# A change to a kernel

A Trainium2 kernel in Tile. Each change is traced through the code before it is run; then its result is given, and at the end why.

## The inputs

From the reference program:

~~~python
D_MODEL = 1024
BATCH = 1
SEQ = 256
DEPTH = 2
F32 = jnp.float32
CTX_LEN = 256
GRID_W = 64
N_EVEN = (DEPTH + 1) // 2
N_ODD = DEPTH // 2
N_MOD = 6
NORM_EPS = 1e-6
ML_HEADS = 4
ML_DH = 128
ML_W = ML_HEADS * ML_DH
ML_CHUNK = 64
AT_HEADS = 8
AT_KV = 2
AT_G = AT_HEADS // AT_KV
AT_DH = 64
AT_W = AT_HEADS * AT_DH
AT_KVW = AT_KV * AT_DH
Q_BLOCK = 128
ROPE_THETA = 10000.0
ROPE_NF = AT_DH // 4
EV_SPLITS = (ML_W, 2 * ML_W, 3 * ML_W, 4 * ML_W, 4 * ML_W + 4 * ML_HEADS,
             4 * ML_W + 4 * ML_HEADS + AT_W, 4 * ML_W + 4 * ML_HEADS + AT_W + AT_KVW)
EV_IN = 4 * ML_W + 4 * ML_HEADS + AT_W + 2 * AT_KVW
EV_MIX = ML_W + AT_W
S5_W = 512
S5_GSIZE = 16
S5_GROUPS = S5_W // S5_GSIZE
S5_N = 64
S5_CHUNK = 128
SSD_HEADS = 8
SSD_P = 64
SSD_W = SSD_HEADS * SSD_P
SSD_G = 2
SSD_N = 128
SSD_CONV = 3
SSD_CHUNK = 128
SSD_CONV_CH = SSD_W + 2 * SSD_G * SSD_N
OD_SPLITS = (S5_W, S5_W + SSD_W, S5_W + SSD_W + SSD_CONV_CH)
OD_MIX = S5_W + SSD_W
MOE_GROUPS = 4
~~~

The reference program's inputs, by name, type and shape:

~~~text
x: float32 [1, 256, 1024]
c: float32 [1, 1024]
ctx: float32 [1, 256, 1024]
c_ctx: float32 [1024]
ada_w: float32 [2, 1024, 6144]
ada_b: float32 [2, 6144]
norm_mix: float32 [2, 1024]
norm_ffn: float32 [2, 1024]
ev_w_in: float32 [1, 1024, 2832]
ev_w_out: float32 [1, 1024, 1024]
ml_gate_b: float32 [1, 16]
ml_norm: float32 [1, 512]
at_q_norm: float32 [1, 64]
at_k_norm: float32 [1, 64]
od_w_in: float32 [1, 1024, 2064]
od_w_out: float32 [1, 1024, 1024]
s5_a_re: float32 [1, 2, 32, 64]
s5_a_im: float32 [1, 2, 32, 64]
s5_log_dt: float32 [1, 2, 32]
s5_b_re: float32 [1, 2, 32, 64, 16]
s5_b_im: float32 [1, 2, 32, 64, 16]
s5_c_re: float32 [1, 2, 32, 16, 64]
s5_c_im: float32 [1, 2, 32, 16, 64]
s5_d: float32 [1, 512]
s5_glu_w: float32 [1, 512, 512]
s5_glu_b: float32 [1, 512]
ssd_conv_w: float32 [1, 3, 1024]
ssd_conv_b: float32 [1, 1024]
ssd_dt_bias: float32 [1, 2, 8]
ssd_a_log: float32 [1, 2, 8]
ssd_d: float32 [1, 8]
ssd_norm: float32 [1, 512]
moe_gr_w: float32 [2, 1024, 4]
moe_gr_b: float32 [2, 4]
moe_er_w: float32 [2, 1024, 16]
moe_er_b: float32 [2, 16]
moe_w_gate: float32 [2, 16, 1024, 512]
moe_w_up: float32 [2, 16, 1024, 512]
moe_w_down: float32 [2, 16, 512, 1024]
~~~

## The kernel

This version passes the check below. Parts that the changes do not touch are left out, as marked.

~~~python
import math
from itertools import chain, cycle
from contextlib import ExitStack, contextmanager
import concourse.bass as bass
import concourse.tile as tile
from concourse import mybir
from concourse._compat import with_exitstack
from concourse.bass import ds
F32 = mybir.dt.float32
F32R = mybir.dt.float32r
BF = mybir.dt.bfloat16
I32 = mybir.dt.int32
# ... lines 13 to 17 left out
DRAM = bass.MemoryType.DRAM
D = 1024
KD = 8
T = 512
NT = 4
EPS = 1e-6
NEG = -1.0e30
class Net:
    def __init__(self, ctx, tc, a):
        self.tc, self.nc, self.a = tc, tc.nc, a
        self.n, self.shsc, self.md, self.mcol, self.bgw, self.pools = 0, {}, {}, {}, iter(()), []
        ctx.enter_context(tc.manual_schedule(engines={mybir.EngineType.SP}))
        self.const = ctx.enter_context(tc.tile_pool(name="const", bufs=1))
        self.dr = ctx.enter_context(tc.tile_pool(name="dr", bufs=1, space=DRAM))
    @contextmanager
    def sub(self, name, **sb):
        with self.tc.tile_pool(name=name, bufs=1, reuse_waits="tile") as p:
            self.pools.append((p, sb))
            yield
            self.pools.pop()
    @contextmanager
    def phase(self, name, ps, **sb):
        with self.tc.tile_pool(name=name + "s", bufs=2, reuse_waits="tile") as self.sm, self.sub(name, **sb), \
                self.tc.tile_pool(name=name + "p", bufs=1, space=PSUM, reuse_waits="tile") as self.pp:
            self.npb = ps
            yield
    def nm(self, s):
        self.n += 1
        return f"{s}_{self.n}"
    def t(self, tag, shape, dt=F32):
        p, sb = next(x for x in reversed(self.pools) if tag in x[1])
        if isinstance(sb[tag], str):
            return self.t(sb[tag], shape, dt)
        if not isinstance(sb[tag], int):
            return self.t(next(sb[tag]), shape, dt)
        return p.tile(list(shape), dt, name=self.nm(tag), tag=tag, bufs=sb[tag])
    def ps(self, shape=(128, 512), tag="ps", dt=F32):
        if isinstance(self.npb[tag], str):
            tag = self.npb[tag]
        return self.pp.tile(list(shape), dt, name=self.nm("ps"), tag=tag, bufs=self.npb[tag])
    def split(self, hi, lo, src, eng=None):
        self.nc.scalar.copy(hi, src)
        (eng or self.nc.vector).tensor_sub(lo, src, hi.bitcast(F32))
# ... lines 61 to 69 left out
        nc.vector.tensor_scalar(i0, v.bitcast(I32), 1, None, op0=ALU.logical_shift_right)
# ... lines 71 to 80 left out
    def setup(self):
# ... lines 82 to 89 left out
        self.ident = c.tile([128, 128], F32, name="ident")
        nc.vector.tensor_scalar(self.ident, jp, 0.0, None, op0=ALU.is_equal)
# ... lines 92 to 98 left out
    def x(self, i):
        return self.xs[i // 2][:, i % 2, :]
# ... lines 101 to 117 left out
    def ada_a(self, l):
# ... lines 119 to 135 left out
        sh = self.const.tile([128, 2, KD], F32, name=self.nm("sh"), tag="shc", bufs=2)
# ... lines 137 to 145 left out
    def ada_b(self, l):
        nc = self.nc
        self.mcol[l] = self.const.tile([128, 2, 2, KD], F32, name=self.nm("mcol"), tag="mcol", bufs=2)
        md = self.md[l] = self.dr.tile([2, 4096], F32, name=self.nm("mod"))
# ... lines 150 to 172 left out
        for _ in range(n):
# ... lines 174 to 176 left out
    def after(self, ins, *deps):
        for d in deps:
            self.tc.add_manual_dep(ins.ins, d.ins.name, mybir.DependencyInfo(mybir.DependencyClass.NoSync, mybir.DependencyReason.DATA),
                                   reason="slots")
# ... lines 181 to 207 left out
                p = self.ps(tag=("ps", "a", "b")[kp % 3])
# ... lines 209 to 224 left out
    def h1T(self, out, xT, sh, sc, chunked=False):
# ... lines 226 to 245 left out
class Even(Net):
    def even_consts(self):
# ... lines 248 to 252 left out
        self.m0, self.m1 = mk[:, 0:512], mk[:, 384:896]
# ... lines 254 to 264 left out
        for j in range(2):
            g = self.ag[:, j, :]
            gs = g.rearrange("p (r s f) -> p r s f", r=2, s=2)[:, :, ::-1, :]
# ... lines 268 to 271 left out
    def in_w(self, src, c0, c1, eng=None, lo="wl"):
        src, n = src.rearrange("(p k) f -> p k f", k=KD), c1 - c0
        return self.split_w([(lambda w, k=k: [(w, src[:, k:k + 4, c0:c1])]) for k in (0, 4)], n, ("wh", lo), eng)
    def split_w(self, loads, n, tags, eng=None, hold=()):
# ... lines 276 to 290 left out
    def attn_prep(self, ax, i, qT, kT, va):
# ... lines 292 to 303 left out
        for j, (c0, nh) in enumerate(((16, 8), (528, 2))):
            src = ax[:, c0:c0 + 64 * nh]
            dst = self.t("s2", [128, 512])[:, :64 * nh]
# ... lines 307 to 309 left out
            else:
                t = self.t("s2", [128, 512])[:, :64 * nh]
                s4 = src.rearrange("p (h r s f) -> p h r s f", r=2, s=2, f=16)
# ... lines 313 to 407 left out
    def mlstm(self, cols, nM, qT, kT, v1, hh):
# ... lines 409 to 411 left out
        for h in range(ML_H):
            W = []
# ... lines 414 to 435 left out
            for sb in range(4):
# ... lines 437 to 439 left out
                for d in range(2):
                    w, offs, _ = W[d]
# ... lines 442 to 444 left out
            for tb in range(4):
                pn = self.ps([128, 2, 129], "b")
                for d in range(2):
                    w, _, where = W[d]
# ... lines 449 to 474 left out
    def even(self, hT, bg):
# ... lines 476 to 482 left out
        for j, (c0, c1) in enumerate(((0, 262), (262, 524), (524, 784))):
            w = self.in_w(src, 2048 + c0, 2048 + c1)
            for i in range(NT):
                p = self.ps([128, c1 - c0])
                self.nat(p, hT, w, i)
                if (i + j) % 2:
                    nc.scalar.copy(ax[i][:, c0:c1], p)
                else:
                    nc.vector.tensor_copy(ax[i][:, c0:c1], p)
            self.bg(next(bg))
        for i in range(NT):
# ... lines 494 to 497 left out
        mixA = [self.t("mA", [128, 4, T], F32R) for _ in range(2)]
        self.attn(qTa, kTa, va, mixA)
        cols, nM = self.ml_gates(gp)
        qT = self.t("m8", [128, ML_H, T])
        kT = self.t("m8", [128, ML_H, T])
        for j, dst in enumerate((qT, kT)):
            for hp in range(2):
                w = self.in_w(src, 512 * j + 256 * hp, 512 * j + 256 * hp + 256)
                for h in range(2 * hp, 2 * hp + 2):
                    p = self.ps()
                    self.tra(p, hT, w, (h % 2) * 128)
                    if j:
                        nc.vector.tensor_scalar(dst[:, h, :], p, 128 ** -0.5, None, op0=ALU.mult)
                    else:
                        nc.scalar.copy(dst[:, h, :], p)
                self.bg(next(bg))
        v1 = self.t("m8", [128, NT, ML_H, 130])
        nc.gpsimd.memset(v1[:, :, :, 128:130], 1.0)
        for c in range(2):
            w = self.in_w(src, 1024 + 256 * c, 1280 + 256 * c)
            for i in range(NT):
                p = self.ps([128, 256])
# ... lines 520 to 525 stand in the diff
            w = self.in_w(src, 1536 + 256 * c, 1792 + 256 * c)
            for i in range(NT):
                p = self.ps([128, 256])
                self.nat(p, hT, w, i)
                og, h = self.t("og", [128, 256]), hh[:, i, 2 * c:2 * c + 2, :].rearrange("p h d -> p (h d)")
                nc.scalar.activation(og, p, AF.Sigmoid)
                nc.gpsimd.tensor_mul(og, og, mlg[:, 256 * c:256 * c + 256])
                nc.gpsimd.tensor_mul(h, h, og)
            self.bg(next(bg))
        mixM = [self.t("hT", [128, 4, T], F32R) for _ in range(2)]
# ... lines 536 to 538 left out
    def out_proj0(self, mix):
        wo = self.a["ev_w_out"][0]
        for ins in self.load_x():
            self.after(ins, self.lastW, self.lastP)
        ws = []
        for c, tags in enumerate((("wh", "wl"), ("wh", "wl"), ("hT", "hT"), ("m8", "m8"))):
            f = slice(256 * c, 256 * c + 256)
# ... lines 546 to 548 left out
            ws.append(self.split_w(loads, 256, tags, hold=(self.lastW, self.lastP)))
        def mm(p, i, c4):
            for k in range(KD):
                o = self.mm3(p, self.hk(mix, k, slice(i * 128, i * 128 + 128)), [z[:, k, :] for z in ws[c4]], k == 0, k == KD - 1)
            return o
        self.out_proj(mm, 0, range(NT), (self.lastP,))
    def out_proj(self, mm, l, tiles, hold):
        nc, g = self.nc, {}
        conds = sorted({0 if i < 2 else 1 for i in tiles})
        for r in conds:
            g[r] = self.bcast(self.md[l], r, 0, *hold)
        self.moe_prep(l, len(tiles), conds, hold)
        late, n = None, len(tiles)
# ... lines 562 to 566 left out
                p = self.ps([128, 256], ("ps", "a")[c4 % 2])
# ... lines 568 to 577 left out
    def layer0(self):
        with self.phase("E", dict(ps=2, a=2, b=2, o=1, d=1), wh=2, wl=2), self.sub("Eh", hT=4), \
# ... lines 580 to 588 left out
            xT = [self.t("m8", [128, 4, T]) for _ in range(2)]
# ... lines 590 to 609 left out
NE = 16
class Moe(Even):
    def moe_consts(self):
# ... lines 613 to 617 left out
        self.slot = c.tile([128, 96], F32, name="slot")
        nc.gpsimd.iota(self.slot, pattern=[[1, 96]], base=1, channel_multiplier=0, allow_small_or_imprecise_dtypes=True)
# ... lines 620 to 625 left out
    def first_max(self, v, nt):
# ... lines 627 to 634 left out
        oh = self.sm.tile([128, nt, 4], F32, name=self.nm("foh"), tag="foh", bufs=3)
        nc.vector.tensor_tensor(oh, k, km[:, :, None].to_broadcast([128, nt, 4]), op=ALU.is_equal)
        return oh, m
    def moe_prep(self, l, nt, conds, hold):
        nc = self.nc
        if l == 0:
            self.h2d = self.dr.tile([nt * 128, D], F32, name=self.nm("h2d"))
        else:
            self.hN = self.const.tile([128, nt, D], F32, name=self.nm("x"), tag="x", bufs=2)
# ... lines 644 to 663 left out
        self.lg = self.const.tile([128, nt, 20], F32, name=self.nm("lg"), tag="lg", bufs=1)
    def moe_norm(self, l, j, i, chunk, ss, last):
# ... lines 666 to 672 left out
        xT = self.t("s2", [128, 2, 128])
# ... lines 674 to 676 left out
        for k in range(2):
            kk = 2 * chunk + k
# ... lines 679 to 703 left out
    def route(self, lg, nt):
        nc, sm = self.nc, self.sm
# ... lines 706 to 710 left out
        gs = sm.tile([128, 2, nt], F32, name=self.nm("gs"), tag="gs")
# ... lines 712 to 720 left out
        w = self.const.tile([128, 2, nt], F32, name=self.nm("wj"), tag="wj", bufs=1)
# ... lines 722 to 727 left out
        self.OH = OH = []
        for oh in (oh1, oh2):
            o = sm.tile([128, nt, 16], F32, name=self.nm("OH"), tag="OH")
            nc.vector.tensor_mul(o.rearrange("p n (g i) -> p n g i", g=4), bc(ohg[:, :, :, None], 128, nt, 4, 4),
                                 bc(oh[:, :, None, :], 128, nt, 4, 4))
            OH.append(o)
        sel = sm.tile([128, nt, 16], BF, name=self.nm("sel"), tag="sel")
        nc.vector.tensor_add(sel, OH[0], OH[1])
        pr_ = self.ps([128, nt + 1, 16], "tr")
# ... lines 737 to 741 left out
        self.R1 = sm.tile([128, nt, 16], F32, name=self.nm("R1"), tag="R1", bufs=1)
        nc.vector.scalar_tensor_tensor(self.R1, pr_[:, 0:nt, :], 1.0, sel, op0=ALU.add, op1=ALU.mult)
        cm = sm.tile([128, 2], F32, name=self.nm("cm"), tag="cm")
        nc.vector.tensor_reduce(cm[:, 0:1], pr_[:, nt, :], axis=AX.X, op=ALU.max)
        ci = sm.tile([128, 1], I32, name=self.nm("ci"), tag="ci", bufs=1)
        nc.vector.tensor_copy(ci, cm[:, 0:1])
        return w, ci
    def ranks(self, nt, V=True):
        nc, sm = self.nc, self.sm
        self.V, self.rank = [], []
        for j in range(2):
            t = sm.tile([128, nt, 16], F32, name=self.nm("rt"), tag="rtmp")
            nc.vector.tensor_mul(t, self.OH[j], self.R1)
            rk = sm.tile([128, nt], F32, name=self.nm("rk"), tag="rk")
            nc.vector.tensor_reduce(rk, t, axis=AX.X, op=ALU.add)
            self.rank.append(rk)
            if V:
                v = sm.tile([128, nt, 32], BF, name=self.nm("V"), tag="V")
                nc.vector.tensor_scalar(v[:, :, 0:16], self.OH[j], self.pcol[:, j:j + 1], None, op0=ALU.mult)
                nc.vector.tensor_mul(v[:, :, 16:32], self.OH[j], self.irow[:, 0:nt, :])
                self.V.append(v)
    def slots(self, nt, C, rnd, tag=""):
        nc, sm = self.nc, self.sm
        p = self.ps([C, 32], "tr")
        for j in range(2):
            for i in range(nt):
                o = sm.tile([128, C], BF, name=self.nm("oh"), tag="ohs", bufs=4)
                nc.vector.tensor_scalar(o, self.slot[:, :C], self.rank[j][:, i:i + 1], float(-C * rnd), op0=ALU.subtract, op1=ALU.is_equal)
                nc.tensor.matmul(p, o, self.V[j][:, i, :], start=(j == 0 and i == 0), stop=(j == 1 and i == nt - 1))
        f = sm.tile([C, 4, 16], F32, name=self.nm("ixf"), tag="ixf")
        nc.vector.tensor_scalar(f[:, 0, :], p[:, 16:32], 256.0, -1.0, op0=ALU.mult, op1=ALU.add)
        nc.vector.tensor_add(f[:, 1, :], f[:, 0, :], p[:, 0:16])
        nc.vector.tensor_scalar(f[:, 2, :], f[:, 1, :], 0.0, None, op0=ALU.max)
        gi = sm.tile([C, 2, 16], I32, name=self.nm("gi"), tag="gi" + tag, bufs=1)
        nc.vector.tensor_copy(gi[:, 0, :], f[:, 2, :])
        nc.vector.tensor_scalar(gi[:, 1, :], gi[:, 0, :], 1, None, op0=ALU.logical_shift_right)
        nc.vector.tensor_scalar(f[:, 3, :], f[:, 1, :], 0.0, 65536.0, op0=ALU.is_lt, op1=ALU.mult)
        nc.vector.tensor_add(f[:, 3, :], f[:, 3, :], f[:, 1, :])
        si = sm.tile([128, 2, 16], I32, name=self.nm("si"), tag="si" + tag, bufs=1)
        for b, (n, s) in enumerate(((2, 64), (4, 32))[:1 + (C > 64)]):
            for c in range(n):
                nc.vector.tensor_scalar(si[c * s:(c + 1) * s, b, :], f[64 * b:64 * b + s, 3, :], float(n), float(c), op0=ALU.mult, op1=ALU.add)
        return gi[:, 1, :], si
    def expert_w(self, l, e, eng=None):
        nc, a = self.nc, self.a
        eng = eng or (nc.sync,)
        self.lastD = d = []
        gu = [[self.t("w", [128, 4, 512]) for _ in range(2)] for _ in range(2)]
        wd = [self.t("w", [128, 2, D]) for _ in range(2)]
        for h in range(2):
            for t, nm in zip(gu, ("moe_w_gate", "moe_w_up")):
                d.append(eng[0].dma_start(t[h], a[nm][l, ds(e, 1)].rearrange("o (p h k) f -> p (o h) k f", h=2, k=4)[:, h]))
        for h in range(2):
            eng[-1].dma_start(wd[h], a["moe_w_down"][l, ds(e, 1)].rearrange("o (h p k) f -> (o h) p k f", h=2, k=2)[h])
        return (lambda k: gu[0][k // 4][:, k % 4, :], lambda k: gu[1][k // 4][:, k % 4, :], lambda h, k: wd[h][:, k, :])
    def gather(self, gi, C):
        nc = self.nc
        xg = self.t("xg", [C, D])
        self.lastG = nc.gpsimd.indirect_dma_start(out=xg, out_offset=None, in_=self.h2d[:, :],
                                                  in_offset=bass.IndirectOffsetOnAxis(ap=gi, axis=0))
        xv = xg.rearrange("q (d b) -> q b d", b=KD)
        xT = self.t("xT", [128, KD, C])
        for q in range(2):
            p = self.ps([128, 4, C], "x")
            for k in range(4):
                nc.tensor.transpose(p[:, k, :], xv[:, 4 * q + k, :], self.ident[:C, :C])
            if q:
                nc.scalar.copy(xT[:, 4:8, :], p)
            else:
                nc.vector.tensor_copy(xT[:, 0:4, :], p)
        return xT
    def expert_up(self, xT, ws, C):
        nc = self.nc
        wg, wu, _ = ws
        P = self.ps(tag="gu")
        Q = self.ps([128, 256], "gu") if C > 64 else None
        for k in range(KD):
            for j in range(4):
                self.up = nc.tensor.matmul(P[32 * j:32 * j + 32, :], xT[:, k, 32 * (j % 2):32 * (j % 2) + 32], (wg, wu)[j // 2](k),
                                           start=(k == 0), stop=(k == KD - 1))
            for j in range(4 if C > 64 else 0):
                nc.tensor.matmul(Q[32 * j:32 * j + 32, :], xT[:, k, 64:96], (wg, wu)[j // 2](k)[:, (j % 2) * 256:(j % 2) * 256 + 256],
                                 start=(k == 0), stop=(k == KD - 1))
        act = []
        for p, n in ((P, 512), (Q, 256))[:1 + (C > 64)]:
            s = self.t("s2", [64, 512])[:, :n]
            nc.scalar.activation(s, p[0:64, :], AF.Silu)
            nc.vector.tensor_mul(s, s, p[64:128, :])
            act.append(s)
        return act
    def expert_down(self, act, ws, si, C):
        nc, wd = self.nc, ws[2]
        tr = self.ps([128, 384], "tr")
        n1 = 384 if C > 64 else 256
        for n in range(4):
            h, kk = divmod(n, 2)
            nc.tensor.transpose(tr[:, n * 64:n * 64 + 64], act[0][:, h * 256 + kk:(h + 1) * 256:2], self.ident[0:64, 0:64])
        for kk in range(2 if C > 64 else 0):
            nc.tensor.transpose(tr[:, 256 + kk * 64:320 + kk * 64], act[1][:, kk::2], self.ident[0:64, 0:64])
        aT = self.t("aT", [128, 384])
        self.lastA = nc.vector.tensor_copy(aT[:, :n1], tr[:, :n1])
        O = self.ps(tag="o")
        O2 = self.ps([128, 256], "o") if C > 64 else None
        for n in range(4):
            h, kk = divmod(n, 2)
            for j in range(4):
                hf, b = divmod(j, 2)
                nc.tensor.matmul(O[32 * j:32 * j + 32, :], aT[:, n * 64 + 32 * b:n * 64 + 32 * b + 32], wd(h, kk)[:, hf * 512:hf * 512 + 512],
                                 start=(n == 0), stop=(n == 3))
            o = 256 + kk * 64 + 32 * h
            for c in range(4 if C > 64 else 0):
                nc.tensor.matmul(O2[32 * c:32 * c + 32, :], aT[:, o:o + 32], wd(h, kk)[:, c * 256:c * 256 + 256],
                                 start=(n == 0), stop=(n == 3))
        y = self.t("y2", [128, 512])
        nc.scalar.copy(y, O)
        self.scatter(y, si[0], 512)
        if C > 64:
            y = self.t("y1", [128, 256])
            nc.vector.tensor_copy(y, O2)
            self.scatter(y, si[1], 256)
    def scatter(self, y, idx, n):
        rows = self.yd.rearrange("t (c f) -> (t c) f", f=n)
        st = self.nc.gpsimd.indirect_dma_start(out=rows, out_offset=bass.IndirectOffsetOnAxis(ap=idx, axis=0), in_=y, in_offset=None,
                                               bounds_check=rows.shape[0] - 1, oob_is_err=False)
# ... lines 866 to 961 stand in the diff
        p = self.ps([128, 2, 16], "o")
        for j in range(2):
            for i in range(nt):
                o = sm.tile([128, 2, 64], F32, name=self.nm("oh"), tag="ohc")
                nc.vector.tensor_scalar(o, self.slot[:, None, 0:64].to_broadcast([128, 2, 64]), self.rank[j][:, i:i + 1], None, op0=ALU.is_equal)
                v = sm.tile([128, 2, 16], F32, name=self.nm("vc"), tag="vc")
                nc.vector.tensor_scalar(v[:, 0, :], self.OH[j][:, i, :], self.tok1[:, i:i + 1], None, op0=ALU.mult)
                nc.vector.tensor_scalar(v[:, 1, :], self.OH[j][:, i, :], w[:, j, i:i + 1], None, op0=ALU.mult)
# ... lines 970 to 973 left out
    def pick(self, e0, nt):
        nc = self.nc
        S = []
        for j in range(nt):
            o = self.t("S", [128, 4, 64], F32R)
            nc.vector.tensor_tensor(o, self.slot[:, None, 0:64].to_broadcast([128, 4, 64]),
                                    self.R1[:, j, e0:e0 + 4, None].to_broadcast([128, 4, 64]), op=ALU.is_equal)
            S.append(o.rearrange("p e s -> p (e s)"))
        xT = self.t("xT", [128, KD, 256])
        for kp in range(KD // 2):
            p = self.ps([128, 2, 256], "x" if e0 else "acc")
            for kk in range(2):
                for j in range(nt):
                    for z in range(2):
                        nc.tensor.matmul(p[:, kk, :], self.hs[z][:, j, :].rearrange("q (d b) -> q b d", b=KD)[:, 2 * kp + kk, :], S[j],
                                         start=(j == 0 and z == 0), stop=(j == nt - 1 and z == 1))
            o = xT[:, 2 * kp:2 * kp + 2, :]
            if kp % 2:
                nc.scalar.copy(o, p)
            else:
                nc.vector.tensor_copy(o, p)
        return [xT[:, :, 64 * i:64 * i + 64] for i in range(4)]
    def expert_tr(self, act):
        nc = self.nc
        tr = self.ps([128, 256], "o")
        for n in range(4):
            h, kk = divmod(n, 2)
            self.after(nc.tensor.transpose(tr[:, n * 64:n * 64 + 64], act[0][:, h * 256 + kk:(h + 1) * 256:2], self.ident[0:64, 0:64]), self.up)
        aT = self.t("aT", [128, 256])
        nc.vector.tensor_copy(aT, tr)
        return aT
    def expert_out(self, aT, ws, e, sc):
        nc, wd = self.nc, ws[2]
        dst = self.t("D", [128, 256], F32R)
        nc.vector.tensor_scalar(dst, self.trow, sc[:, 0, e:e + 1], None, op0=ALU.is_equal)
        O = self.ps(tag="o")
        for n in range(4):
            h, kk = divmod(n, 2)
            for j in range(4):
                hf, b = divmod(j, 2)
# ... lines 1014 to 1016 left out
        nc.scalar.activation(y[0], O, AF.Copy, scale=sc[:, 1, e:e + 1])
        nc.vector.scalar_tensor_tensor(y[1], O, sc[:, 1, e:e + 1], y[0].bitcast(F32), op0=ALU.mult, op1=ALU.subtract)
        return y, dst
    def expert_sum(self, r, acc, first, last):
        y, dst = r
        for j in range(len(acc)):
            for z in range(2):
                for hf in range(2):
                    h = slice(64 * hf, 64 * hf + 64)
                    self.nc.tensor.matmul(acc[j][hf], dst[h, j * 128:(j + 1) * 128], y[z][h, :], start=(first and z == 0), stop=(last and z == 1))
    def moe1(self, out):
        nc, nt, C = self.nc, 2, 64
        with self.phase("M1", dict(gu=2, x=1, o=1, acc=4, tr="o"), wb=2), self.sub("M1h", hs=2), self.sub("M1e", we=2), \
                self.sub("M1d", xT=2, S=2, s2=3, aT=2, yh=2, yl=2, D=2, tr=1, y2="yh", xg="w", cy="w"), self.sub("M1a", wa=8), \
                self.sub("M1c", wc=4, w=cycle(["wc"] * 4 + ["wa"] * 8 + ["wb"] * 2 + ["we"] * 2)):
            with self.tc.high_priority(offset=2000):
                ws = {0: self.expert_w(1, 0, (nc.gpsimd, nc.sync))}
            self.trow = self.t("tr", [128, 256])
# ... lines 1035 to 1037 left out
            self.hs = [self.t("hs", [128, nt, D], F32R) for _ in range(2)]
            for j in range(nt):
                for f in (slice(0, 512), slice(512, 1024)):
                    nc.scalar.copy(self.hs[0][:, j, f], self.hN[:, j, f])
                    nc.gpsimd.tensor_sub(self.hs[1][:, j, f], self.hN[:, j, f], self.hs[0][:, j, f].bitcast(F32))
            self.wj, ci = self.route(self.lg, nt)
            xT = self.pick(0, nt)
            sc = self.slot_cols(nt, self.wj)
            acc = [[self.ps(tag="acc") for _ in range(2)] for _ in range(nt)]
            act, res = None, []
            for e in range(NE + 2):
                if e < NE:
                    if e % 4 == 2 and e + 2 < NE:
                        xT += self.pick(e + 2, nt)
# ... lines 1052 to 1058 stand in the diff
                    act = self.expert_up(xT[e], ws[e], C)
                if 0 < e <= NE:
                    aT = self.expert_tr(prev)
                if e > 1:
                    self.expert_sum(res.pop(0), acc, e == 2, e == NE + 1)
                if 0 < e <= NE:
# ... lines 1065 to 1071 stand in the diff
                    t = self.t("s2", [128, 512])
                    nc.vector.tensor_mul(t, acc[j][hf], g[:, f])
                    x = self.x(2 + j)[:, f]
                    (nc.gpsimd if hf else nc.vector).tensor_add(x, x, t)
                nc.sync.dma_start(out[j * 128:(j + 1) * 128, :], self.x(2 + j))
SH = 8
# ... lines 1078 to 1083 stand in the diff
    def exp_acc(self, out, x):
        nc, sh = self.nc, list(x.shape)
        t = [self.sm_t(sh, f"ea{i}") for i in range(3)]
        ki = self.sm_t(sh, "eai", I32)
        nc.vector.tensor_scalar(t[0], x, -87.0, 87.0, op0=ALU.max, op1=ALU.min)
        nc.vector.tensor_scalar(t[1], t[0], 1.0 / math.log(2.0), 12582912.0, op0=ALU.mult, op1=ALU.add)
        nc.vector.tensor_scalar(t[1], t[1], 12582912.0, None, op0=ALU.subtract)
# ... lines 1091 to 1100 left out
    def log1p(self, out, e):
        nc, sh = self.nc, list(e.shape)
        z, z2, p = (self.sm_t(sh, f"lp{i}") for i in range(3))
# ... lines 1104 to 1111 left out
    def sincos(self, s, c, th):
        nc, sh = self.nc, list(th.shape)
        k, r, q = (self.sm_t(sh, f"sc{i}") for i in range(3))
# ... lines 1115 to 1126 left out
    def cmul(self, o, a, b, t, eng=None):
# ... lines 1128 to 1139 left out
        for j, nm in enumerate(("s5_b_re", "s5_b_im")):
# ... lines 1141 to 1144 left out
        self.raw = self.t("raw", [32, 2, 128])
        for j, nm in enumerate(("s5_a_re", "s5_a_im")):
# ... lines 1147 to 1152 left out
    def s5_params(self):
        nc, raw, br, ld = self.nc, self.raw, self.br, self.ld
        p = self.ps([128, 2, 32], "tr")
# ... lines 1156 to 1165 left out
        self.pw = pw = self.t("pw", [128, 9, 2, 32])
# ... lines 1167 to 1194 left out
        self.ct = bc[:, 1].rearrange("p r (d h) c -> p r d h c", d=2)
# ... lines 1196 to 1200 left out
        for l in range(5):
            if l == 0:
                q = pw[:, 8]
# ... lines 1204 to 1210 left out
    def s5_v(self, d):
        V = [self.t("v", [128, 16, 8, 16]) for _ in range(2)]
        tmp = self.t("cy", [128, 16, 8, 16])
        pb = []
        for r in range(2):
            v = self.pw[:, 0:8, r, d * 16:(d + 1) * 16].rearrange("p e h -> p h e")
            if d == 0:
                v = v[:, :, ::-1]
            pb.append(v[:, :, :, None].to_broadcast([128, 16, 8, 16]))
# ... lines 1220 to 1222 left out
    def s5_min(self, V, tags):
        nc, mi = self.nc, []
        for r in range(2):
            m = self.t(tags[r], [128, 16, 128])
            for q in range(4):
                p = self.ps(tag=("a", "b")[q % 2])
                for j in range(4):
                    nc.tensor.transpose(p[:, j * 128:(j + 1) * 128], V[r][:, 4 * q + j].rearrange("p s c -> p (s c)"), self.ident)
                nc.scalar.copy(m[:, 4 * q:4 * q + 4, :].rearrange("p h n -> p (h n)"), p)
            mi.append(m)
        return mi
    def s5_c(self, j, q):
        nc, d = self.nc, q // 2
        src = self.a[("s5_c_re", "s5_c_im")[j]][0, d].rearrange("(g h) c n -> (h c) g n", g=2)
        t = self.t("ctr", [128, 2, 64])
        self.after(nc.gpsimd.dma_start(t, src[(q % 2) * 128:(q % 2) * 128 + 128]), self.gathered)
# ... lines 1239 to 1255 stand in the diff
        (dk, idq), sk = self.dk, self.t("sk", [128, 8, 16])
        nc.vector.tensor_mul(sk, dk[:, :, None].to_broadcast([128, 8, 16]), idq[:, None, :].to_broadcast([128, 8, 16]))
        for x in range(4):
            for gp in range(2):
                p = self.ps([128, 240], "ps")
                h = slice(gp * 64, gp * 64 + 64)
                def bb(r, d, gh):
                    o = ((r * 2 + d) * 16 + gh) * 16
                    return self.bf[h, o:o + 32]
                for q in range(4):
                    gh = 4 * x + q
                    o = p[32 * q:32 * q + 32]
                    for d in range(2):
                        for r in range(2):
                            c0 = self.ct[h, r, d, gh, :]
# ... lines 1271 to 1278 left out
                nc.scalar.copy(E[:, gp * 4 + x, :], p)
                yield
        nc.gpsimd.tensor_add(E[:, :, 112:128], E[:, :, 112:128], sk)
        for q in range(4):
            nc.gpsimd.dma_start(self.ed[:, :, q, :], E[32 * q:32 * q + 16])
        tb.append(self.s5_skew())
        yield
    def s5_out(self, d, tag):
        ca = [self.t(tag, [128, 16, 8, 16]) for _ in range(2)]
        for r in range(2):
            self.nc.sync.dma_start(ca[r].rearrange("p h e c -> p (h e c)"), self.cad[2 * d + r])
        return ca
# ... lines 1291 to 1313 left out
        for hf in range(2):
# ... lines 1315 to 1403 left out
        for hf in range(2):
# ... lines 1405 to 1442 left out
        p = self.ps([128, 8, 4], "tr")
# ... lines 1444 to 1476 left out
    def ssd_dt(self, hT, R):
# ... lines 1478 to 1480 left out
        wd = self.t("wh", [128, KD, 128], F32R)
# ... lines 1482 to 1488 left out
        dr = self.t("s2", [32, 512])
# ... lines 1490 to 1545 left out
    def ssd_in(self, hT, R):
        nc = self.nc
        xsT = self.t("xsT", [128, 4, T])
# ... lines 1549 to 1563 left out
        nz = self.t("nz", [128, 2, 1024])
# ... lines 1565 to 1588 left out
    def ssd(self, R, mix):
# ... lines 1590 to 1593 left out
        for d in range(2):
            order = (0, 1, 2) if d == 0 else (1, 0, 3)
            st = sts[:, d]
# ... lines 1597 to 1616 left out
        ys = []
# ... lines 1618 to 1645 left out
        for i, y in enumerate(ys):
            nc.vector.tensor_mul(y, y, R["z"][:, i, :])
            scr = self.t("s2", [128, 512])
# ... lines 1649 to 1652 left out
        for i, y in enumerate(ys):
            nc.vector.scalar_tensor_tensor(y, y, r[:, i:i + 1], self.sng, op0=ALU.mult, op1=ALU.mult)
            p = self.ps()
            for k in range(4):
                self.lastS = nc.tensor.transpose(p[:, k * 128:(k + 1) * 128], y[:, k * 128:(k + 1) * 128], self.ident)
            nc.scalar.copy(mix[:, :, i * 128:(i + 1) * 128], p.rearrange("p (k t) -> p k t", k=4))
            yield
    def odd_consts(self):
        nc = self.nc
        c = self.t("oc", [128, 5, 128])
        for j, (op, s) in enumerate(((ALU.is_ge, None), (ALU.is_le, None), (ALU.is_lt, NEG), (ALU.is_gt, NEG))):
# ... lines 1664 to 1669 left out
    def odd_tables(self):
        self.odd_loads()
        for _ in range(3):
            yield
        self.s5_params()
        yield
        for j in range(2):
            for q in range(4):
                self.s5_c(j, q)
                yield
        self.ssd_consts()
        yield
        self.sV = []
# ... lines 1683 to 1701 stand in the diff
            with self.sub("OA", hT=4, w=2, zT="s4"):
                with self.sub("O1", wh=2, wl=1):
                    hT = self.h1_tiles()
                    w = self.u_w(0)
                    self.h1T(hT, xT, *self.shsc[1], True)
                    self.odd_consts()
                    self.ssd_loads()
                    xs = self.t("xs", [128, 2, 2, 2 * SEGS, 16])
# ... lines 1710 to 1715 stand in the diff
                    self.s5_scan(xs)
                    self.ssd_in(hT, R)
                    tb = [self.s5_out(0, "v")]
            with self.sub("OC", ca=2, wp=1, E=1, sk="s2"):
                tb.append(self.s5_out(1, "ca"))
                gw = self.glu_w()
                mix = self.t("acsb", [128, KD, 256])
                mix5, mixS = mix[:, 0:4], mix[:, 4:8]
                steps = dict(S=self.ssd(R, mixS), I=self.s5_intra(tb), Y=self.s5_y(U, xs, tb))
                for step in STEPS:
                    next(steps[step], None)
# ... lines 1727 to 1729 left out
    def out_w1(self):
        nc, wo = self.nc, self.a["od_w_out"][0]
        ws = []
        for c in range(4):
            w, f = self.t("v", [128, KD, 256]), slice(256 * c, 256 * c + 256)
            for x in range(8):
                self.after(nc.sync.dma_start(w[16 * x:16 * x + 16, 0:4], wo[64 * x:64 * x + 64, f].rearrange("(q c) f -> c q f", q=4)), self.lastS)
            nc.sync.dma_start(w[:, 4:8], wo[512:1024, f].rearrange("(k p) f -> p k f", p=128))
            ws.append(w)
        return ws
    def out_proj1(self, mix, ws):
        def mm(p, i, c4):
            for k in range(KD):
                o = self.nc.tensor.matmul(p, mix[k // 4][:, k % 4, i * 128 - 256:i * 128 - 128], ws[c4][:, k, :], start=(k == 0), stop=(k == KD - 1))
# ... lines 1744 to 1776 left out
~~~

## The check

Each version is built for the chip and then run in the instruction-level simulator with its race detector on. The run must end, and the outputs must be finite and agree with the reference within bounds. A version can fail by a data race, a semaphore race, a deadlock, NaN or inf, wrong values, a read of memory that it has not written, or a refusal by the build. The simulator fills memory that was never written with NaN and refuses most reads of bytes that still belong to an earlier tile. Tile gives a tile its slot at its first write; tiles of one tag take their slots in the order in which the code first writes them, while other ready work may be reordered; a deadlock over slots is found when the kernel is built. The race detector takes semaphore waits and drains, with what follows from them, as order. Queue order serves between TensorE's matmuls and transposes, except in the row-tile case below; on another engine it does not order a compute instruction's write after an earlier compute instruction's read, whatever the distance. It also counts as data races, when nothing orders them, two engines on one PSUM bank and 32-partition quadrant, reads included; two matmuls from different row tiles of one tiling mode into one bank and quadrant; and two Pool instructions in which different Q7 cores both read or both write the same 16 partitions, the cores being counted from each operand's start partition. A wait on an engine's compute instruction covers its earlier compute instructions. Most reads of SBUF or PSUM bytes last written under another tensor's name are refused, padding included.

## Change 1, to the kernel above

~~~diff
--- before.py
+++ after.py
@@ -520,6 +520,10 @@
                 self.nat(p, hT, w, i)
                 nc.vector.tensor_copy(v1[:, i, 2 * c:2 * c + 2, 0:128], p.rearrange("p (h d) -> p h d", h=2))
             self.bg(next(bg))
+        self.yd = self.dr.tile([2 * T, D], F32, name="yd")
+        for i in range(NT):
+            nc.gpsimd.dma_start(self.yd[i * 256:(i + 1) * 256].rearrange("(p n) (m f) -> p (n m) f", p=128, f=256),
+                                self.m0[:, None, 128:384].to_broadcast([128, 8, 256]))
         hh = self.t("m8", [128, NT, ML_H, 128])
         fin = self.mlstm(cols, nM, qT, kT, v1, hh)
         for c in range(2):
@@ -866,96 +870,134 @@
         for o in self.scats:
             self.tc.declare_no_dep(st.ins, o.ins, reason="rows of other slots")
         self.scats.append(st)
-    def overflow(self, l, nt, C, ci):
-        nc = self.nc
+    def overflow(self, l, tiles, C, ci, g):
+        nc, nt = self.nc, len(tiles)
         rounds = range(1, -(-nt * 128 // C))
-        R, g = len(rounds), 1 + (C > 64)
+        R, nb = len(rounds), 1 + (C > 64)
         cnt = nc.values_load(ci[0:1, 0:1], min_val=0, max_val=nt * 128)
         with self.tc.If(cnt > C):
-            if l:
-                self.to_dram(nt)
+            self.to_dram(l, nt)
             gt = self.dr.tile([NE, R, C], I32, name=self.nm("gt"))
-            st = self.dr.tile([NE, R, 128, g], I32, name=self.nm("st"))
+            st = self.dr.tile([NE, R, 128, nb], I32, name=self.nm("st"))
             for r in rounds:
                 gi, si = self.slots(nt, C, r, "o")
                 nc.gpsimd.dma_start(gt[:, r - 1, :].rearrange("e c -> c e"), gi)
-                for b in range(g):
+                for b in range(nb):
                     nc.gpsimd.dma_start(st[:, r - 1, :, b].rearrange("e p -> p e"), si[:, b, :])
             with self.tc.For_i(0, NE) as e:
                 ws = self.expert_w(l, e)
                 gi = self.sm.tile([C, R], I32, name=self.nm("ogi"), tag="ogi", bufs=1)
                 nc.gpsimd.dma_start(gi, gt[ds(e, 1)].rearrange("o r c -> c (o r)"))
-                si = self.sm.tile([128, R, g], I32, name=self.nm("osi"), tag="osi", bufs=1)
+                si = self.sm.tile([128, R, nb], I32, name=self.nm("osi"), tag="osi", bufs=1)
                 nc.gpsimd.dma_start(si, st[ds(e, 1)].rearrange("o r p b -> p (o r) b"))
                 for r in range(R):
                     xT = self.gather(gi[:, r:r + 1], C)
                     self.scats = []
-                    self.expert_down(self.expert_up(xT, ws, C), ws, [si[:, r, b:b + 1] for b in range(g)], C)
-            if l:
-                self.combine(l, (2, 3), ("cy", "cy"), {1: self.g1})
+                    self.expert_down(self.expert_up(xT, ws, C), ws, [si[:, r, b:b + 1] for b in range(nb)], C)
+            self.combine(tiles, ["cy"] * nt, g)
         self.scats = []
-    def to_dram(self, nt):
-        nc = self.nc
-        self.ranks(nt)
-        self.h2d = self.dr.tile([nt * 128, D], F32, name=self.nm("h2d"))
+    def to_dram(self, l, nt):
+        nc = self.nc
         self.yd = self.dr.tile([2 * nt * 128, D], F32, name=self.nm("yd"))
         z = self.t("cy", [128, 2, D])
         nc.gpsimd.memset(z, 0.0)
+        if l:
+            self.ranks(nt)
+            self.h2d = self.dr.tile([nt * 128, D], F32, name=self.nm("h2d"))
         for j in range(nt):
-            nc.sync.dma_start(self.h2d[j * 128:(j + 1) * 128, :], self.hN[:, j, :])
+            if l:
+                nc.sync.dma_start(self.h2d[j * 128:(j + 1) * 128, :], self.hN[:, j, :])
             nc.sync.dma_start(self.yd[j * 256:(j + 1) * 256, :].rearrange("(p j) f -> p j f", j=2), z)
-    def moe(self, l, tiles, beside, tail):
-        nc, nt = self.nc, len(tiles)
-        C = 96 if nt == 4 else 64
-        ws = {0: self.expert_w(l, 0)}
-        w, ci = self.route(self.lg, nt)
-        self.ranks(nt)
-        gi, si = self.slots(nt, C, 0)
-        self.yd = self.dr.tile([2 * nt * 128, D], F32, name=self.nm("yd"))
-        self.scats = []
-        ws[1] = self.expert_w(l, 1, (nc.gpsimd, nc.sync))
-        pre = self.lastD
-        xT, gs = [], []
-        for e in range(2):
-            xT.append(self.gather(gi[:, e:e + 1], C))
-            gs.append(self.lastG)
-        self.after(gs[0], pre[1])
-        for d in pre[2:]:
-            self.after(d, gs[1])
-        self.gathered = gs[1]
-        act = None
-        for e in range(NE + 1):
-            if e < NE:
+    def last_rows(self, nt, C):
+        nc, e = self.nc, NE - 1
+        S = self.t("s2", [128, 512])
+        p = self.ps([C, nt, 128], "tr")
+        for i in range(nt):
+            o = S[:, i * 128:i * 128 + C]
+            nc.vector.tensor_scalar(o, self.slot[:, :C], self.R1[:, i, e:e + 1], None, op0=ALU.is_equal)
+            nc.tensor.transpose(p[:, i, :], o, self.ident)
+        dst = self.t("dst", [C, nt * 128], F32R)
+        nc.scalar.copy(dst, p.rearrange("c i t -> c (i t)"))
+        w = self.sm.tile([128, 2, nt], F32, name=self.nm("wl"), tag="wl", bufs=1)
+        for j in range(2):
+            nc.vector.tensor_mul(w[:, j, :], self.wj[:, j, :], self.OH[j][:, :, e])
+        nc.vector.tensor_add(w[:, 0, :], w[:, 0, :], w[:, 1, :])
+        return dst, w[:, 0, :]
+    def last_down(self, act, wd, C):
+        nc = self.nc
+        tr = self.ps([128, 384], "tr")
+        for n in range(4):
+            h, kk = divmod(n, 2)
+            nc.tensor.transpose(tr[:, n * 64:n * 64 + 64], act[0][:, h * 256 + kk:(h + 1) * 256:2], self.ident[0:64, 0:64])
+        for kk in range(2):
+            nc.tensor.transpose(tr[:, 256 + kk * 64:320 + kk * 64], act[1][:, kk::2], self.ident[0:64, 0:64])
+        aT = self.t("aT", [128, 4, C])
+        nc.vector.tensor_copy(aT[:, :, 0:64], tr[:, 0:256].rearrange("p (n s) -> p n s", n=4))
+        nc.vector.tensor_copy(aT[:, :, 64:96].rearrange("p (h k) s -> p h k s", h=2), tr[:, 256:384].rearrange("p (k h s) -> p h k s", k=2, h=2))
+        y = [self.t("xg", [C, D], F32R) for _ in range(2)]
+        for hf in range(2):
+            O, f = self.ps([C, 512], "o"), slice(512 * hf, 512 * hf + 512)
+            for n in range(4):
+                nc.tensor.matmul(O, aT[:, n, :], wd(*divmod(n, 2))[:, f], start=(n == 0), stop=(n == 3))
+            self.split(y[0][:, f], y[1][:, f], O)
+        return y
+    def moe0(self):
+        with self.phase("M0", dict(x=1, gu=4, tr=1, o=2, ps="gu"), xg=3, xT=2, s2=4, aT=2, y2=2, y1=2, cy=2, raw=1, ctr=1, dst="y2"), \
+                self.sub("M0b", wb=5), self.sub("M0a", wa=5, w=cycle(["wa"] * 5 + ["wb"] * 5)):
+            nc, nt, C, l, beside = self.nc, NT, 96, 0, self.odd_tables()
+            ws = {0: self.expert_w(l, 0)}
+            self.wj, ci = self.route(self.lg, nt)
+            self.ranks(nt)
+            gi, si = self.slots(nt, C, 0)
+            self.scats = []
+            ws[1] = self.expert_w(l, 1, (nc.gpsimd, nc.sync))
+            pre = self.lastD
+            xT, gs = [], []
+            for e in range(2):
+                xT.append(self.gather(gi[:, e:e + 1], C))
+                gs.append(self.lastG)
+            self.after(gs[0], pre[1])
+            for d in pre[2:]:
+                self.after(d, gs[1])
+            self.gathered = gs[1]
+            act = None
+            for e in range(NE):
                 if e + 2 < NE:
                     with self.tc.high_priority(offset=200):
                         xT.append(self.gather(gi[:, e + 2:e + 3], C))
                 if e not in ws:
                     ws[e] = self.expert_w(l, e)
-            if e:
-                self.expert_down(act, ws[e - 1], [si[:, b, e - 1:e] for b in range(2)], C)
-            if e < NE:
+                if e:
+                    self.expert_down(act, ws[e - 1], [si[:, b, e - 1:e] for b in range(2)], C)
                 act = self.expert_up(xT[e], ws[e], C)
+                next(beside, None)
             next(beside, None)
-        tail()
-        self.overflow(l, nt, C, ci)
-        self.wj = w
-    def combine(self, l, tiles, tags, g=None):
-        nc, g, w = self.nc, g or {}, self.wj
+            dst, wl = self.last_rows(nt, C)
+            gr = self.t("cy", [128, 2, D])
+            for r in range(2):
+                nc.gpsimd.dma_start(gr[:, r, :], self.md[l][r:r + 1, 3 * D:4 * D].to_broadcast([128, D]))
+            g = {r: gr[:, r, :] for r in range(2)}
+            self.combine(range(nt), ["w"] * nt, g)
+            y = self.last_down(act, ws[NE - 1][2], C)
+            self.overflow(l, range(nt), C, ci, g)
+            for i in range(nt):
+                for hf in range(2):
+                    f, p = slice(512 * hf, 512 * hf + 512), self.ps(tag="gu")
+                    for z in range(2):
+                        nc.tensor.matmul(p, dst[:, i * 128:(i + 1) * 128], y[z][:, f], start=(z == 0), stop=(z == 1))
+                    t = self.t("s2", [128, 512])
+                    nc.vector.scalar_tensor_tensor(t, p, wl[:, i:i + 1], g[i // 2][:, f], op0=ALU.mult, op1=ALU.mult)
+                    x = self.x(i)[:, f]
+                    (nc.gpsimd if hf else nc.vector).tensor_add(x, x, t)
+    def combine(self, tiles, tags, g):
+        nc, w = self.nc, self.wj
         for j, i in enumerate(tiles):
-            r = 0 if i < 2 else 1
-            if r not in g:
-                g[r] = self.t("s4", [128, D])
-                nc.sync.dma_start(g[r], self.md[l][r:r + 1, 3 * D:4 * D].to_broadcast([128, D]))
             y = self.t(tags[j], [128, 2, D])
             nc.sync.dma_start(y, self.yd[j * 256:(j + 1) * 256, :].rearrange("(p j) f -> p j f", j=2))
             nc.scalar.activation(y[:, 0, :], y[:, 0, :], AF.Copy, scale=w[:, 0, j:j + 1])
             nc.vector.scalar_tensor_tensor(y[:, 0, :], y[:, 1, :], w[:, 1, j:j + 1], y[:, 0, :], op0=ALU.mult, op1=ALU.add)
-            nc.vector.tensor_mul(y[:, 0, :], y[:, 0, :], g[r])
+            nc.gpsimd.tensor_mul(y[:, 0, :], y[:, 0, :], g[0 if i < 2 else 1])
             nc.vector.tensor_add(self.x(i), self.x(i), y[:, 0, :])
-    def moe0(self):
-        with self.phase("M0", dict(x=1, gu=4, tr=1, o=2, ps="gu"), xg=3, xT=2, s2=4, aT=2, y2=2, y1=2, cy=2, raw=1, ctr=1, ca="w", ct="cy"), \
-                self.sub("M0b", wb=5), self.sub("M0a", wa=5, w=cycle(["wa"] * 5 + ["wb"] * 5)):
-            self.moe(0, range(NT), self.odd_tables(), self.odd_out)
     def slot_cols(self, nt, w):
         nc, sm = self.nc, self.sm
         self.ranks(nt, False)
@@ -1052,7 +1094,7 @@
                     if e not in ws:
                         ws[e] = self.expert_w(1, e)
                     if e == NE - 1:
-                        g = self.g1 = self.t("w", [128, D])
+                        g = self.t("w", [128, D])
                         nc.sync.dma_start(g, self.md[1][1:2, 3 * D:4 * D].to_broadcast([128, D]))
                 prev = act
                 if e < NE - 1:
@@ -1065,7 +1107,7 @@
                     res.append(self.expert_out(aT, ws[e - 1], e - 1, sc))
                 if e == NE - 1:
                     act = self.expert_up(xT[e], ws[e], C)
-            self.overflow(1, nt, C, ci)
+            self.overflow(1, (2, 3), C, ci, {1: g})
             for j in range(nt):
                 for hf in range(2):
                     f = slice(512 * hf, 512 * hf + 512)
@@ -1078,6 +1120,7 @@
 PI = math.pi
 SEGS = 32
 STEPS = "IISSIISISIIIIYSYSYSYYSYYYYY"
+S5_CA = ((0, 0, 0, ("v", "nz")), (0, 1, 1, ("xsT", "acsb")), (1, 0, 0, ("v", "nz")), (1, 1, 1, ("xsT", "acsb")))
 class Odd(Moe):
     def sm_t(self, shape, tag, dt=F32, bufs=1):
         return self.sm.tile(list(shape), dt, name=self.nm(tag), tag=tag, bufs=bufs)
@@ -1239,17 +1282,19 @@
         p = self.ps([128, 128], "tr")
         nc.tensor.transpose(p, t.rearrange("p g n -> p (g n)"), self.ident)
         nc.scalar.mul(self.ct[:, j].rearrange("p d h c -> p (d h c)")[:, q * 128:(q + 1) * 128], p, (1.0, -1.0)[j])
-    def s5_ca(self, d, eng, *hold):
+    def s5_ca(self):
         sh = [128, 16, 8, 16]
-        ca = [self.t("ca", sh) for _ in range(2)]
-        b = [self.pw[:, 1:9, r, d * 16:(d + 1) * 16].rearrange("p e h -> p h e")[:, :, :, None].to_broadcast(sh) for r in range(2)]
-        c = [self.ct[:, r, d, :, None, :].to_broadcast(sh) for r in range(2)]
-        for r, e in enumerate(eng):
-            t = self.t("ct", sh)
-            self.after(e.tensor_mul(ca[r], c[r], b[0]), *hold)
-            self.after(e.tensor_mul(t, c[1 - r], b[1]), *hold)
-            (e.tensor_sub if r else e.tensor_add)(ca[r], ca[r], t)
-            self.nc.sync.dma_start(self.cad[2 * d + r], ca[r].rearrange("p h e c -> p (h e c)"))
+        self.cad = self.dr.tile([4, 128, 2048], F32, name="cad")
+        self.ed = self.dr.tile([16, 8, 4, 240], F32, name="ed")
+        for d, r, e, tags in S5_CA:
+            e = (self.nc.vector, self.nc.gpsimd)[e]
+            b = [self.pw[:, 1:9, r, d * 16:(d + 1) * 16].rearrange("p e h -> p h e")[:, :, :, None].to_broadcast(sh) for r in range(2)]
+            c = [self.ct[:, r, d, :, None, :].to_broadcast(sh) for r in range(2)]
+            ca, t = (self.t(tag, sh) for tag in tags)
+            e.tensor_mul(ca, c[r], b[0])
+            e.tensor_mul(t, c[1 - r], b[1])
+            (e.tensor_sub if r else e.tensor_add)(ca, ca, t)
+            self.nc.sync.dma_start(self.cad[2 * d + r], ca.rearrange("p h e c -> p (h e c)"))
     def s5_intra(self, tb):
         nc, a = self.nc, self.a
         E = self.t("E", [128, 8, 240])
@@ -1683,19 +1728,12 @@
         for d in range(2):
             self.sV.append(self.s5_v(d))
             yield
-    def odd_out(self):
-        self.cad = self.dr.tile([4, 128, 2048], F32, name="cad")
-        self.ed = self.dr.tile([16, 8, 4, 240], F32, name="ed")
-        v, g = self.nc.vector, self.nc.gpsimd
-        self.s5_ca(0, (v, g))
-        self.s5_ca(1, (v, v), self.lastA)
     def layer1(self):
         nc = self.nc
         with self.phase("O", dict(ps=3, a=2, b=2, o=1), s2=5, s4=2, nz=1, scr=1, acsb=1, m8="nz"), \
                 self.sub("O9", xs=1, oc=1, LL=1, xsT=1, sct=2):
             xT = self.t("xs", [128, KD, T])
-            with self.sub("O0", y=1):
-                self.combine(0, range(NT), ("xsT", "nz", "acsb", "y"))
+            with self.sub("O0"):
                 mi = [self.s5_min(self.sV[0], ("LL", "v")), self.s5_min(self.sV[1], ("v", "v"))]
                 xT = [xT[:, 0:4], xT[:, 4:8]]
                 self.xnT(xT, True)
@@ -1710,6 +1748,7 @@
                     U = self.s5_u(hT, w)
                 with self.sub("O2", wh=3, wl=3):
                     R = {}
+                    self.s5_ca()
                     self.ssd_dt(hT, R)
                     for d in range(2):
                         self.s5_x(d, mi[d], U, xs[:, d])
~~~

### Trace

1. Hunks in order.
- `even`: allocates DRAM `yd` [1024, 1024] early and fills it by four GpSimd DMAs from `m0[:, 128:384]`, broadcast 8 times.
- `overflow`: takes `tiles` and `g`; `to_dram` and `combine` now run inside the `If` for both layers.
- `to_dram`: new zeroed `yd` always; `ranks` and `h2d` only for layer 1.
- New `last_rows` (tags s2, PSUM tr, `dst`→y2, sm `wl`) and `last_down` (tr, aT, xg, PSUM o).
- `moe0` absorbs `moe`; expert 15 is not scattered; `combine` uses tag w; `gr` on cy; final matmuls on gu; `ca`, `ct` aliases removed.
- `combine`: gate multiply moves to GpSimd.
- `moe1`: `g1` becomes local and is passed on.
- `s5_ca` moves to phase O2 with tags v, nz, xsT, acsb; `odd_out` and layer 1's `combine` removed.

2. Is the fill of `yd` zero? Each DMA writes 256 rows × 1024, 8 × 256 per partition, matching the source [128, 8, 256]; destination elements are named once. `m0[:, 128:384]` is `mk[:, 128:384]`, and `m1` starts at `mk[:, 384]`. The lines that write `mk` are left out, so the value cannot be confirmed. The rows of expert 15 are then at least written, so finite. The fill precedes the scatters in trace order and the `declare_no_dep` covers only scatter pairs.

3. Loop count. e=0: gather 2, up(0). e=1: down(0), up(1). e=13: gather 15. e=15: down(14), up(15). Experts 0..14 scatter; `act` holds expert 15. `next(beside)` runs 16+1 = 17 times, as before. `odd_tables` needs 3+1+8+1 = 13 yields, then two `s5_v`: finished by call 15.

4. Tag w slots. `cycle(["wa"]*5+["wb"]*5)`, 6 tiles per expert, 96 tiles in all. Expert 15 takes indices 90..95: gu at 90..93 (wa), `wd[0]` at 94 (wa), `wd[1]` at 95 (wb). `combine` takes 96..99, all wb. The wb ring of 5 holds 85..89 (expert 14), then 95, 96..99. Tiles 95 and 96..99 reuse the slots of 85..89, released after up(14) and down(14). Tile 95 stays live for `last_down` while the other four wb slots serve `combine`: exactly five, no cycle. Shape [128, 2, 1024] fp32 is 8 KiB, the same as `wd`. If `s5_v` draws tag `v` it is not aliased to w in the printed dict.

5. Tag cy, two slots. `s5_v` takes `tmp` twice, both released after their vector work. `gr` takes one slot and lives to the end. Inside the `If`: `z`, then four `combine` tiles, pass one after another through the other slot; `z` is released after its DMAs, each `y` after its add. Serial, but it closes.

6. Tags live across the `If`. `dst` sits in y2 (2 slots); `expert_down` inside takes y2 once per round and releases it after the scatter, so one free slot suffices. `y` of `last_down` holds two of three xg slots; `gather` inside takes the third, released after its transposes. All gathers of the main loop ended before up(15), so `y[0]`, `y[1]` get slots. s2 (4 slots): `act` holds two, `S` one, freed after its transposes. Expert weights inside the `If`: six w tiles, indices 100..105, five wa and one wb, all free after `last_down`.

7. PSUM tr, one slot. Order of first writes: down(14)'s `tr`, `last_rows`' `p`, `last_down`'s `tr`. Does `last_rows` wait on anything later? It reads `slot`, `R1`, `ident`, `wj` and `OH` only. `p` is [96, 4, 128] fp32 = 2048 bytes, one bank. `dst` needs a y2 slot: down(13)'s, freed by its scatter. No cycle. Bank total x1+gu4+tr1+o2 = 8, unchanged.

8. `last_rows` data. `o = S[:, i*128:i*128+96]` is written and only that slice is read, so the gaps 96..127 are untouched. Transposing [128, 96] gives [96, 128] with the full `ident`. `slot` holds 1..96; `R1` is (count+1)·sel, so 0 for unselected tokens, and ranks above 96 match nothing and go to overflow. In `slots`, round 0 puts rank k in row k−1; `dst[k−1, token]` agrees. `dst` is float32r written by `scalar.copy`, as `split` writes `hi`. `OH` has two slots for two tiles and is not reallocated in M0; `wl` sums the two weights where expert 15 is chosen.

9. `last_down` indices. `act[1]` is [64, 256]: partition 32·h + s, column c, hidden h·256 + c (j%2 picks the column half in `Q`). Transpose kk lands at columns 256 + kk·64 + 32h + s. The copy maps `(k h s)` to aT index n = 2h+k, columns 64..95; `wd(*divmod(n, 2))` is `wd(h, kk)`. The first four blocks use the same n. aT is 4·96 = 384 columns, the same size as before, and every column is written. `O` [96, 512] is one bank, `start` on n==0 only, one group per tile. The two halves use the two o slots. In `split`, ScalarE reads `O`, and VectorE's read depends on `hi`, so the two engines do not meet on the bank.

10. Empty slots. Rows of `y` for unused slots come from token 0 (`max` with 0), finite, times a zero row of `dst`. Final matmul: K = 96 for `dst[:, i*128:...]` and `y[z][:, f]`, both float32r, out [128, 512]. The `scalar_tensor_tensor` has one PSUM input, `p`; GpSimd touches SBUF only, all operands from partition 0. `g[i // 2]` gives 0,0,1,1, matching `0 if i < 2 else 1`.

11. Double counting? The main `combine` is traced before `to_dram` rebinds `self.yd`, so it reads the early tensor. Overflow rows go to a fresh zeroed `yd` and are added separately; in the first `combine` those tokens' rows keep the fill. The first `combine` depends on the fill being zero (step 2). `self.wj` is set before use. Layer 1's path keeps the same operations.

12. `s5_ca` slots. nz, acsb, xsT have one slot each; with `combine` removed from O0 they are empty unless left-out lines use them earlier. nz: `t` of rows 0 and 2, then `ssd_in`'s `nz`; xsT and acsb likewise; each 8 KiB, as the earlier `combine` tiles were. Tag v: its pool size is left out. `sV` takes four tiles; `mi` takes three v tiles, the first while V0[1], V1[0], V1[1] are live and after V0[0] is freed, or a spare. After O0, three `mi` tiles stay live until `s5_x`. With four slots one is free: `ca` row 0 takes it, is released after its DMA, row 2 follows. Neither waits on `s5_x`. Later `s5_out(0, "v")` waits on `cad`, written earlier in trace order, and on `s5_x`. If `m8`→nz holds a long-lived tile from `ssd_loads`, a cycle could form; those lines are left out.

13. `cad`, `ed` are created before `s5_out` and `s5_intra`. The index 2d+r covers 0..3; the arithmetic is unchanged. Consecutive GpSimd operations are data-dependent and start at partition 0.

14. Weighing. No certain fault follows from the printed lines. The riskiest new access is `combine` reading `yd` rows never scattered, closed for initialisation by the four `nc.gpsimd.dma_start(self.yd[...])` fills; the zero value rests on unseen lines. Next come slot cycles around the `If` and on nz. The forecast is a pass, with wrong values or deadlock as residual risks.

Verdict before the run: it passes the check (chance of passing: 62 in 100).

### Result

The version deadlocked.

~~~text
DeadlockException: Deadlock detected!
Tile xg_1304_7209 (needed by I-6951, BassTileConditionalBlock from kernel.py::878) is waiting for a slot of tag 'xg' of pool 'M0' (bufs=3); only 2 of that tag's slots are held (by xg_1228_6921, xg_1229_6922), but this control-flow block can't start until as many are free as its body uses.
If the tiles on a line above must be live at the same time, raise bufs= for their tag or give some of them another tag.
  line 1812, in kernel: with tile.TileContext(nc) as tc:
~~~

## Trying a fix

Block I-6951, the `If` of `overflow`, waits for free `xg` slots for its body; xg_1304_7209 is a body tile. With `nt` 4 and C 96 there are five rounds, so five `gather` tiles on three slots. The change made `last_down` put both `y` tiles on `xg` (xg_1228_6921, xg_1229_6922) and reads them after the block: one slot stays free, and neither side can move. Taking them one by one inside does not help. `dst` likewise holds one of two `y2` slots, and `gr` one of two `cy` slots. Moving `overflow` behind the last loop frees `y` and `dst` without extra space. `gr` is needed inside, so it goes to `w`, whose tiles have its size and spare slots.

~~~diff
--- before.py
+++ after.py
@@ -974,5 +974,5 @@
             next(beside, None)
             dst, wl = self.last_rows(nt, C)
-            gr = self.t("cy", [128, 2, D])
+            gr = self.t("w", [128, 2, D])
             for r in range(2):
                 nc.gpsimd.dma_start(gr[:, r, :], self.md[l][r:r + 1, 3 * D:4 * D].to_broadcast([128, D]))
@@ -980,5 +980,4 @@
             self.combine(range(nt), ["w"] * nt, g)
             y = self.last_down(act, ws[NE - 1][2], C)
-            self.overflow(l, range(nt), C, ci, g)
             for i in range(nt):
                 for hf in range(2):
@@ -990,4 +989,5 @@
                     x = self.x(i)[:, f]
                     (nc.gpsimd if hf else nc.vector).tensor_add(x, x, t)
+            self.overflow(l, range(nt), C, ci, g)
     def combine(self, tiles, tags, g):
         nc, w = self.nc, self.wj
~~~

Before the block all `xg`, `y2` and `cy` slots now fall free. `gr` takes `w` index 96, in wb; `combine` takes 97 to 100, and the body 101 to 106, four wa and two wb. With `gr` held, wb still has four free slots. Index 100 waits only for expert 15's up matmuls, traced earlier. No space is added. The fill value of `m0` and the layer 1 slots of `s5_ca` remain the hidden risks. Chance of passing: 71 in 100.

The patched version passed the check.

The pass confirms that nothing held across the block stops it any longer; no chip run was made. The patch cures the fault for the check and adds no space. It gives up the block's place ahead of the last adds: `overflow` now stands behind them. The `xg`, `y2` and `cy` changes ran together, so neither a stall on `y2` or `cy` alone nor the need for `gr`'s move is shown.

## Why change 1 failed

The deciding rule comes from the message: on a tag such as `xg`, whose held tiles the body does not use, a control-flow block starts only when as many slots are free as its body uses, so the prospect of passing tiles serially through fewer slots does not let it start. The body need not have a slot for each tile: the patched version passes with five `gather` tiles on the three `xg` slots. Before the change, no `xg` tile outlived the expert loop, and `overflow` was the last allocating call of `moe`. The build objects while it orders the instructions.

On a chip. The build stops while the instructions are being ordered, so no program exists and nothing reaches a chip.

The trace in hindsight. Step 6 visited the place and closed it wrongly: "`y` of `last_down` holds two of three xg slots; `gather` inside takes the third, released after its transposes." It assumed that tiles inside the `If` can pass one after another through a single free slot, as in straight-line code. No printed line supported that, so the step should have stayed open.

The step never counted the rounds of `for r in range(R)`. Comparing with the earlier `moe` would have shown that tiles held across this block on `xg`, `y2` and `cy` were new.

The same assumption undermines step 6's "one free slot suffices" for `y2`; the patched version does not leave that tag held across the block. Step 14 ranked the `yd` fill first. The patched version changes neither that fill nor the `nz` use, and it passes the check. Step 13's "Consecutive GpSimd operations are data-dependent" is false for the two `e.tensor_mul` calls of `s5_ca`, since neither reads what the other writes; this failure did not turn on it.

To carry over. When a change keeps tiles that a `tc.If` block does not use live across it, and the block's body allocates from their tag, count the slots of that tag that the body uses, which are at most `bufs` however many tiles it takes, against `bufs` minus the slots that those tiles hold. One free slot reused serially did not let this block start.
